# A change to a kernel

A Trainium2 kernel in raw Bass. Each change is traced through the code before it is run; then its result is given, and at the end why.

## The inputs

From the reference program:

~~~python
D_MODEL = 1024
BATCH = 1
SEQ = 256
DEPTH = 2
PLE_DIM = 256
GRID_W = 64
NA_HEADS = 8
NA_HEAD_DIM = 64
NA_ROWS = 8
NA_COLS = 16
NA_BAND = 2 * NA_COLS
NA_NCB = GRID_W // NA_COLS
NA_WIDTH = NA_HEADS * NA_HEAD_DIM
MLA_HEADS = 8
MLA_NOPE = 64
MLA_ROPE = 32
MLA_V = 64
MLA_Q_LORA = 768
MLA_KV_LORA = 256
MLA_WIDTH = MLA_HEADS * MLA_V
ROPE_THETA = 10000.0
Q_BLOCK = 128
N_IN = 3 * NA_WIDTH + MLA_Q_LORA + MLA_KV_LORA + MLA_ROPE + 2 * D_MODEL
D_FF = 2816
N_EXPERTS = 8
TOP_K = 2
D_FF_EXPERT = 3584
N_DENSE = (DEPTH + 1) // 2
N_MOE = DEPTH // 2
DEEPNORM_ALPHA = (2 * DEPTH) ** 0.25
DEEPNORM_BETA = (8 * DEPTH) ** -0.25
LN_EPS = 1e-5
RMS_EPS = 1e-6
MASK_VALUE = -1e30
DEPTH_2 = 1
HEAD_DIM = 64
N_HEADS_A = 4
N_HEADS_C = 4
N_HEADS_D = 4
CONV_CH = 4 * HEAD_DIM
CONV_K = 3
MIX_WIDTH = (N_HEADS_A + N_HEADS_C + N_HEADS_D) * HEAD_DIM + CONV_CH
N_GROUPS = MIX_WIDTH // HEAD_DIM
BLOCK = 128
CMP_LEN = 32
CMP_STRIDE = 16
CMP_HIDDEN = 256
SEL_BLOCK = 64
N_SELECT = 16
def setup_inputs(seed=0):
    out = dict(first_inputs(seed))
    for name, value in second_inputs(seed + 1).items():
        if name != "x":
            out[name + "_2"] = value
    return out
def setup_inputs(seed=0):
    import zlib
    import numpy as np
    out = dict(_drawn_inputs(seed))
    spreads = {}
    factors = {'b_gate': 8.0,
     'q_norm_g': 8.0,
     'w_uq': 2.714,
     'kv_norm_g': 8.0,
     'na_rpb': 8.0,
     'moe_b_router': 3.648,
     'b_gate_2': 8.0,
     'g_q_nsa_2': 8.0,
     'g_k_cmp_2': 8.0,
     'g_k_slc_2': 8.0,
     'g_k_win_2': 8.0,
     'pe_k_cmp_2': 7.783,
     'g_q_dil_2': 8.0,
     'g_k_dil_2': 8.0,
     'g_out_2': 3.729,
     'g_ffn_2': 4.663}
    for name, (base, spread) in spreads.items():
        noise = np.random.default_rng([zlib.crc32(name.encode()), seed]).standard_normal(out[name].shape)
        drawn = base * np.exp(spread * noise) if base else spread * noise
        out[name] = jnp.asarray(drawn.astype(out[name].dtype))
    for name, factor in factors.items():
        out[name] = (out[name] * factor).astype(out[name].dtype)
    return out
~~~

## The kernel

This version passes the check below. Parts that the changes do not touch are left out, as marked.

~~~python
from contextlib import ExitStack
import numpy as np
import concourse.bass as bass
from concourse import mybir
from concourse.alu_op_type import AluOpType as ALU
F32 = mybir.dt.float32
F32R = mybir.dt.float32r
I32 = mybir.dt.int32
U32 = mybir.dt.uint32
ACT = mybir.ActivationFunctionType
AX_X = mybir.AxisListType.X
P = 128
SEQ = 256
QT = SEQ // P
D = 1024
DT = D // P
# ... lines 17 to 33 left out
LAYER_D = QLT + KVLT + 4 + 1 + NOPE_TILES + 2
def rope_row(h):
    return HD * (h % 2) + ROPE * (h // 2 % 2)
FF = 2816
FT = FF // P
EXPERTS, FFE = 8, 3584
# ... lines 40 to 47 left out
FFT2 = 2816 // P
# ... lines 49 to 61 left out
SLOTS, SLOT = 7, 4096
RING = SLOTS - 2
IN_UNITS = 6 + 4 + 8
FIRST_GATE = IN_UNITS - 8
LAT_UNITS = 3
GROUPS_E = FET // 4
CAP = P
PASSES = -(-SEQ // CAP)
# ... lines 70 to 73 left out
        for _ in range(2):
# ... lines 75 to 88 left out
MOE_ORDER = moe_order()
# ... lines 90 to 93 left out
SHORTS = 6
# ... lines 95 to 109 left out
    out, at = {}, 0
# ... lines 111 to 121 left out
def shape_constants():
# ... lines 123 to 164 left out
    past = np.where(key < np.arange(SEQ)[None, None, :], 0.0, MASKED)
    put2("past", np.concatenate([past[:, i, i * P:] for i in range(QT)], axis=1))
    dc = q - (np.arange(N_CMP) * CMP_STRIDE + CMP_LEN - 1)[None, None, :]
    put2("dist_cmp", np.where(dc >= 0, -dc, -far))
    put2("vis_cmp", dc >= 0)
# ... lines 170 to 176 stand in the diff
        def sb(name, shape, dt=F32):
            base_of[name] = -(-nc.sbuf_base // 32) * 32
            return ctx.enter_context(nc.sbuf_tensor(name, shape, dt))
        def parts(name, of, shape, first=0):
            return nc.alloc_sbuf_tensor_at(name, shape, F32R, offset=base_of[of] + 4 * first)
        def sem(name):
            return ctx.enter_context(nc.semaphore(name))
        ring = sb("weight_ring", [P, SLOTS, SLOT])
        x = sb("residual", [P, DT, SEQ])
        z = sb("pre_norm", [P, DT, SEQ])
        work = sb("work", [P, DT, SEQ])
        arena_gate = sb("arena_gate", [P, 4096])
        arena_mla = sb("arena_mla", [P, 4096])
        arena_o = sb("arena_o", [P, 2048])
# ... lines 191 to 193 left out
        std = sb("std", [P, 2, SEQ])
# ... lines 195 to 208 left out
        def tiles(ap, n):
            return ap.rearrange("p (t s) -> p t s", t=n)
# ... lines 211 to 214 left out
        ring_lo = [parts(f"weights_rest{i}", "weight_ring", [P, SLOT], SLOT * i) for i in range(SLOTS)]
# ... lines 216 to 220 left out
        alpha_ident = std[:, 0, 0:P]
        row_stats, row_mean, row_log, row_root = cut(tmp[:, 1, 0:32], [24, 4, 2, 2])
        merged_parts = [parts("merged_short", "arena_mla", [P, DT, SEQ]), parts("merged_rest", "arena_mla", [P, DT, SEQ], 2048)]
        gates = [work, z]
        q_nope, q_rope, k_nope, k_rope = cut(arena_mla, [NOPE_TILES * SEQ, ROPE_TILES * SEQ, NOPE_TILES * SEQ, SEQ])
        q_nope, q_rope, k_nope = tiles(q_nope, NOPE_TILES), tiles(q_rope, ROPE_TILES), tiles(k_nope, NOPE_TILES)
        o_na, o_mla = [tiles(a, 4) for a in cut(arena_o, [1024, 1024])]
        na_bias = arena_bias[:, :].rearrange("p (h j c) -> p h j c", h=NA_H, j=BIAS_ROWS)
        lat, merged = work, work
        k_unturned = z[:, 0, :]
        in_x = [parts(name, "weight_ring", [P, DT, SEQ], SLOT * RING + 2048 * i) for i, name in enumerate(("layer_in_short", "layer_in_rest"))]
# ... lines 232 to 237 stand in the diff
        ff_w = [parts(f"ffn_weights_short{b}", "arena_gate", [P, 2048], 2048 * (1 - b)) for b in range(2)]
        x_tok = arena_bias[:, 0:2048].rearrange("p (t d) -> p t d", t=QT)
        GROUP_W = 4 * CAP
        x_hi = parts("tokens_short", "arena_mla", [P, DT, CAP])
        x_lo = parts("tokens_rest", "arena_mla", [P, DT, CAP], DT * CAP)
        h_hi = parts("hidden_short", "arena_gate", [P, 2, 4, CAP])
        h_lo = parts("hidden_rest", "arena_gate", [P, 2, 4, CAP], 2 * GROUP_W)
        moe_h = arena_o[:, 0:GROUP_W]
        x_rows = arena_o[:, 512:512 + D]
        first_rows = arena_mla[:, 0:D]
        moe_y = arena_bias[:, 2048:2048 + D]
        shorts = [parts(f"expert_short{i}", of, [P, 2048], first) for i, (of, first) in enumerate(
            (("residual", 0), ("arena_gate", 2048), ("work", 0), ("arena_bias", 0), ("probs", 0), ("arena_mla", 2048)))]
        side_rows = nc.alloc_sbuf_tensor_at("side_rows", [P, D], F32, offset=base_of["std"])
        assert base_of["tmp"] == base_of["std"] + 4 * 2 * SEQ
        picked_rows = [x_rows, side_rows[:, :]]
        pick_gate, put_gate = arena_o[:, 1536:1792].rearrange("p (t c) -> p t c", t=QT), arena_o[:, 1792:2048]
# ... lines 255 to 297 left out
        turn_gates = [small[:, 86 + 4 * i:90 + 4 * i] for i in range(PASSES)]
        last_gate, last_place = small[:, 94:96], route[:, 14:16]
        act_ps = [ctx.enter_context(nc.psum_tensor(f"act_ps{i}", [P, 512], F32)) for i in range(2)]
# ... lines 301 to 308 left out
        first_weights, consts_loaded = sem("first_weights"), sem("consts_loaded")
        bias_loaded, bias_masked = sem("bias_loaded"), sem("bias_masked")
        const2_loaded = sem("const2_loaded")
        weights_here = [sem(f"weights_here{i}") for i in range(RING)]
        act_tile_ready, act_tile_done = sem("act_tile_ready"), sem("act_tile_done")
# ... lines 314 to 319 stand in the diff
        in2_x_short, in2_x_split, in2_act_short, in2_dve_short, in2_w_split = (
            sem("in2_x_short"), sem("in2_x_split"), sem("in2_act_short"), sem("in2_dve_short"), sem("in2_w_split"))
        in_x_short, in_x_split, in_w_short, in_w_split = (
            sem("in_x_short"), sem("in_x_split"), sem("in_w_short"), sem("in_w_split"))
        merged_short, merged_split = sem("merged_short"), sem("merged_split")
        act_w_short, pool_w_short, dve_w_short = sem("act_w_short"), sem("pool_w_short"), sem("dve_w_short")
        pool_w_split, dve_w_split = sem("pool_w_split"), sem("dve_w_split")
        ffn_h_short, ffn_h_ready = sem("ffn_h_short"), sem("ffn_h_ready")
# ... lines 328 to 407 left out
        def ffn_units(f_tiles, n):
            a, d, w, units = n.a, n.d, n.w, []
            for i, (kind, g) in enumerate(ffn_order(f_tiles)):
                if kind == "pair":
                    a, d = a + 2, d + 2
                    units += [("w1", n.block + i, 0, g, (act_tile_ready, a)), ("w3", n.block + i, 1, g, (dve_tile_ready, d))]
                else:
                    for c in range(min(4, f_tiles - 4 * g) // 2):
                        w += 1
                        units.append(("w2", n.block + i, c, 2 * g + c, (down_used, w)))
            return units
# ... lines 419 to 440 left out
        ffn_first = [loads_of(plan)]
# ... lines 442 to 461 left out
        for at, (dmas, what) in enumerate(plan):
# ... lines 463 to 470 left out
        total = n
# ... lines 472 to 480 left out
        def in_units(l):
            units = []
            for i in range(IN_UNITS):
# ... lines 484 to 486 left out
                used = (act_tile_ready, a + 2 * (c + 1))
                if i in (2, 3):
                    used = dve_tile_ready, d + 2 * (c + 1)
                elif i == 4:
                    used = values_unit_used, l + 1
                elif i == 5:
                    used = act_tile_ready, a + 2
# ... lines 494 to 555 left out
        block = ctx.enter_context(nc.Block())
        @block.sync
        def _(sp):
            def load(i):
                dmas, _ = blocks[i]
                for dst, src in dmas(ring[:, i % RING, :]):
                    sp.dma_start(dst, src).then_inc(weights_here[i % RING], 16)
            def load_expert_block(e, b, base):
                kind, g = MOE_ORDER[b]
# ... lines 565 to 567 left out
            def load_experts(turn):
# ... lines 569 to 575 left out
                def rest(e):
# ... lines 577 to 616 left out
        def _(pool):
# ... lines 618 to 629 left out
            for l in range(LAYERS):
# ... lines 631 to 635 left out
                for i in POOL_UNITS:
                    block, c, _ = units[i]
# ... lines 638 to 708 left out
        def _(pe):
# ... lines 710 to 716 left out
            def act_bank():
                i = n.a
                n.a += 1
                if i >= 2:
                    pe.wait_ge(act_tile_done, i - 1)
                return act_ps[i % 2]
            def dve_bank():
                i = n.d
                n.d += 1
                if i >= 2:
                    pe.wait_ge(dve_tile_done, i - 1)
# ... lines 728 to 736 left out
            def feature_tiles(what, w, rhs, tile=P, after=None):
                for j in range(w.shape[2] // tile):
                    out = act_bank() if what == "A" else dve_bank()
                    m = product(out[0:tile, 0:SEQ], cols(w, j * tile, (j + 1) * tile), rhs, after=after if j == 0 else None)
                    m.then_inc(act_tile_ready if what == "A" else dve_tile_ready, 1)
# ... lines 742 to 745 left out
            def norm_sum(matrix, src, after=None):
                product(act_bank()[:, 0:SEQ], [matrix] * len(src), src, after=after).then_inc(act_tile_ready, 1)
# ... lines 748 to 801 left out
                            m = nc.tensor.matmul(out_ps[j["at"], p % 2 * SEQ + skip:(p % 2 + 1) * SEQ], j["v"][i], probsT[0:ks, b, i, 0:SEQ - skip],
                                                 start=i == 0, stop=two[0]["causal"] or i == tiles_k - 1, skip_group_check=skip > 0)
# ... lines 804 to 814 left out
            def split_product(out, w, at, x_parts, first_k=0):
                short, rest = w
                steps = short.shape[1]
                for k in range(steps):
                    for i, (a, x_part) in enumerate(((short, 0), (short, 1), (rest, 0))):
                        m = nc.tensor.matmul(out, a[:, k, at], x_parts[x_part][:, first_k + k, :], start=(k == i == 0),
                                             stop=(k == steps - 1 and i == 2))
                return m
# ... lines 823 to 830 left out
            def merged_rows(l, after):
                for u in range(4):
                    block, c, _ = layer_units(l)[u]
                    pe.wait_ge(*layer_unit_split(l, u))
                    short, rest = tiles(ff_w[u % 2][:, :], 4), tiles(ring_lo[block % RING][:, c * 2048:(c + 1) * 2048], 4)
# ... lines 836 to 846 left out
            def ple_rows(l, after, beside=None):
                for i in range(4, 8):
                    block, c, _ = layer_units(l)[i]
                    pe.wait_ge(*layer_unit_split(l, i))
                    short, rest = tiles(ff_w[i % 2][:, :], 4), tiles(ring_lo[block % RING][:, c * 2048:(c + 1) * 2048], 4)
                    if c == 0:
                        banks = [act_bank(), act_bank()]
                    for r, bank in enumerate(banks):
                        for k in range(4):
                            if i < 6 and r == 0:
                                pe.wait_ge(*after(4 * c + k))
                            for p, (a, w) in enumerate(((0, short), (1, short), (0, rest))):
                                m = nc.tensor.matmul(bank[:, :], ff_x[a][:, 4 * c + k, r * P:(r + 1) * P], w[:, k, :],
                                                     start=(c == k == p == 0), stop=(c == 1 and k == 3 and p == 2))
                        if c:
                            m.then_inc(act_tile_ready, 1)
# ... lines 863 to 867 left out
            def turn_x(l):
                for i in range(QT):
                    for half in range(2):
                        bank = act_bank()
# ... lines 872 to 877 stand in the diff
                banks = [act_bank(), act_bank()]
# ... lines 879 to 887 stand in the diff
                units = ffn_units(f_tiles, n)
                for u, (kind, block, c, pair, _) in enumerate(units):
                    pe.wait_ge(ffn_w_split, n.unit + u + 1)
                    half = slice(c * 2048, (c + 1) * 2048)
                    short, rest = ff_w[u % 2][:, :], ring_lo[block % RING][:, half]
                    if kind == "w2":
                        pe.wait_ge(ffn_h_ready, n.pair + pair + 1)
                        short, rest = tiles(short, 2), tiles(rest, 2)
                        for b in range(4):
                            r, half = slice(b // 2 * P, (b // 2 + 1) * P), slice(b % 2 * 512, (b % 2 + 1) * 512)
                            for k in range(2):
                                for i, (w, h) in enumerate(((short, 0), (short, 1), (rest, 0))):
                                    m = nc.tensor.matmul(acc_ps[b][:, :], ff_h[h][:, pair % 4, k, r], w[:, k, half],
                                                         start=(pair == k == i == 0 and not after), stop=(2 * pair + k == f_tiles - 1 and i == 2),
                                                         skip_group_check=True)
                            if 2 * pair + 2 == f_tiles and b < 3:
                                m.then_inc(acc_ready, 1)
                        m.then_inc(down_used, 1)
                        n.w += 1
                    else:
                        short, rest = tiles(short, DT), tiles(rest, DT)
                        if u == 0 and after:
                            first_gate_tiles((short, rest), after)
                            turned_residual(3, const("ident"))
                            continue
# ... lines 913 to 919 stand in the diff
                n.pair += f_tiles // 2
            def experts(turn):
                base = EXPERTS * turn
                def tokens(it, rows=x_rows):
# ... lines 924 to 927 left out
                def up(it, kind, g, c):
                    u = moe_unit_of(kind, g, c)
                    slot, half = unit_half(u)
                    bank = act_ps[kind == "w3"]
                    if c == 0 and g >= 1:
                        pe.wait_ge(moe_silu_done if kind == "w1" else moe_h_full, it * GROUPS_E + g)
                    if kind == "w1" and g == 0:
                        pe.wait_ge(moe_x_ready, 2 * it + c + 1)
                    pe.wait_ge(*rest_ready(u, it))
                    short, rest = tiles(shorts[u % SHORTS][:, :], 4), tiles(ring_lo[slot][:, half], 4)
# ... lines 938 to 948 left out
                def down(it, g, c):
# ... lines 950 to 956 left out
                    short, rest = tiles(shorts[u % SHORTS][:, :], 2), tiles(ring_lo[slot][:, half], 2)
# ... lines 958 to 990 left out
                else:
                    pe.wait_ge(first_rows_here, 16)
                    tokens(0, first_rows)
                    pe.wait_ge(act_tile_done, n.a)
                    pe.wait_ge(dve_tile_done, n.d)
# ... lines 996 to 1014 left out
            def first_pieces(k):
                if k == DT // 2:
                    pe.wait_ge(weights_here[0], 32)
                return x_here[k // (DT // 2)], 16
            for l in range(LAYERS):
# ... lines 1020 to 1025 left out
                def in_weights(i):
                    block, c, _ = in_units(l)[i]
# ... lines 1028 to 1031 left out
                for i in range(-LAT_UNITS if l else 0, 0):
                    w = in_weights(i)
                    for j in range(2):
                        split_product(dve_bank()[:, 0:SEQ], w, slice(j * P, (j + 1) * P), in_x).then_inc(dve_tile_ready, 1)
                if l:
                    n.block += 2
                for i in range(4):
                    w = in_weights(i)
                    for j in range(2):
                        bank = act_bank() if i < 2 else dve_bank()
                        split_product(bank[:, 0:SEQ], w, slice(j * P, (j + 1) * P), in_x)\
                            .then_inc(act_tile_ready if i < 2 else dve_tile_ready, 1)
# ... lines 1044 to 1052 left out
                for c in range(2):
                    short, rest = in_weights(4 + c)
                    for i in range(QT):
# ... lines 1056 to 1059 left out
                        if c:
                            m.then_inc(act_tile_ready, 1)
# ... lines 1062 to 1066 left out
                for i in (6, 7, 8):
                    w = in_weights(i)
                    for j in range(2):
                        split_product(act_bank()[:, 0:SEQ], w, slice(j * P, (j + 1) * P), lat_x).then_inc(act_tile_ready, 1)
                w = in_weights(9)
                n.block += 3
                for j in range(NOPE_TILES):
                    split_product(dve_bank()[:, 0:SEQ], w, slice(j * P, (j + 1) * P), lat_x, first_k=QLT).then_inc(dve_tile_ready, 1)
# ... lines 1075 to 1135 left out
                        nc.tensor.matmul(bank[:, 0:8], const("before"), sel[:, 0, 0:EXPERTS], start=True, stop=True)
# ... lines 1137 to 1171 left out
            def in2_unit(u):
                block, c, _ = in2_units[u]
# ... lines 1174 to 1235 left out
            def turn_hidden():
                pe.wait_ge(act_tile_done, n.a)
                for at in hid_at:
# ... lines 1239 to 1242 left out
                    m.then_inc(act_tile_ready, 1)
            def compressed():
                w2_k, w2_v = [tiles(a, 2) for a in cut(arena_bias[:, CONST2_N:CONST2_N + 6 * HD], [4 * HD, 2 * HD])]
                pe.wait_ge(act_tile_done, n.a)
                bank = act_bank()
                product(bank[:, 0:N_CMP], k_tiles(w2_k, 2), [hid[:, i, :] for i in range(2)])
                product(bank[0:N_CMP, HD:2 * HD], [hid[:, 2 + i, :] for i in range(2)], k_tiles(w2_v, 2)).then_inc(act_tile_ready, 1)
            mix_w = []
            def mix(group, js):
# ... lines 1252 to 1255 left out
                for j in js:
                    for i in range(2):
# ... lines 1258 to 1260 left out
                        m = nc.tensor.matmul(mix_ps[j // 2][:, j % 2 * SEQ:(j % 2 + 1) * SEQ], mix_w[j // 4][:, k, j % 4 * P:(j % 4 + 1) * P],
                                             work[:, k, :], start=first and i == 0 and j % 2 == 0, stop=last and i == 1,
                                             skip_group_check=True)
                    if last and j % 2:
                        m.then_inc(mix_ready, 1)
            def split_mix(group, js, u):
# ... lines 1267 to 1270 left out
                short, rest = tiles(mix_w_parts[u], 4), tiles(ring_lo[block % RING][:, c * 2048:(c + 1) * 2048], 4)
                for j in js:
                    for i in range(2):
                        for p, (w, part) in enumerate(((short, 0), (short, 1), (rest, 0))):
                            m = nc.tensor.matmul(mix_ps[j // 2][:, j % 2 * SEQ:(j % 2 + 1) * SEQ],
                                                 w[:, 2 * group + i - 4 * c, j % 4 * P:(j % 4 + 1) * P], mix_x[group][part][:, i, :],
                                                 start=first and i == p == 0 and j % 2 == 0, stop=last and i == 1 and p == 2,
                                                 skip_group_check=True)
                    if last and j % 2:
                        m.then_inc(mix_ready, 1)
            def side(p):
# ... lines 1282 to 1304 left out
                elif p == 6:
# ... lines 1306 to 1308 left out
                    pe.wait_ge(dve_tile_done, n.d - 1)
                    mix(GROUP_CONV, range(2 - 2 * held, 4 - 2 * held))
                    pe.wait_ge(dve_tile_done, n.d)
# ... lines 1312 to 1331 left out
        def _(act):
            n = Counts()
            def ready():
                i = n.a
                n.a += 1
                act.wait_ge(act_tile_ready, i + 1)
                return act_ps[i % 2]
            def read(out, func, rows=slice(0, P), width=SEQ, **kw):
                bank = ready()
                nc.scalar.activation(out, bank[rows, 0:width], func, **kw).then_inc(act_tile_done, 1)
# ... lines 1342 to 1345 left out
            def inverse_root_of_sum(two, scale, eps, done):
                read(two[:, 0, :], ACT.Ln, bias=const(eps), scale=scale)
                act.wait_ge(act_tile_done, n.a)
# ... lines 1349 to 1364 left out
            def attention(first, pairs, fill, between=None):
# ... lines 1366 to 1377 left out
                def copy(a):
# ... lines 1379 to 1383 left out
                    nc.scalar.activation(probsT[0:ks, a % 2, :, :].rearrange("p t s -> p (t s)")[:, 0:width],
                                         turn_ps[0:ks, 0:width], ACT.Copy).then_inc(probsT_copied, 1)
                for p in range(pairs + 1):
# ... lines 1387 to 1391 left out
                        copy(at - 1)
                        if between:
                            between(p, 1)
                    if p < pairs:
# ... lines 1396 to 1408 stand in the diff
            def expert_short(it, u, free=True):
                slot, half = unit_half(u)
                b = u // 2
                if u % 2 == 0:
# ... lines 1413 to 1415 left out
                nc.scalar.activation(shorts[u % SHORTS][:, :], ring[:, slot, half], ACT.Copy).then_inc(moe_w_short, 1)
            def load_rows(e, turn):
                act.dma_start(x_rows[:, :], rows_in.rearrange("(n r) d -> n r d", r=CAP)[PASSES * e + turn]).then_inc(x_rows_here, 16)
            def tokens_short(q, half):
                act.wait_ge(x_rows_turned, q + 1)
                nc.scalar.activation(x_hi[:, 4 * half:4 * half + 4, :].rearrange("p k s -> p (k s)"),
                                     job_ps[half][:, 0:GROUP_W], ACT.Copy).then_inc(moe_x_short, 1)
            def experts(turn):
                base = EXPERTS * turn
                def silu(it, g):
                    act.wait_ge(moe_unit_done, it * UNITS + (moe_unit_of("w1", g, 1) + 1))
                    nc.scalar.activation(moe_h[0:CAP, :], act_ps[0][0:CAP, 0:GROUP_W], ACT.Silu).then_inc(moe_silu_done, 1)
# ... lines 1428 to 1431 left out
                def one(it, e, last):
                    nc.scalar.activation(silu_table[:, 0:1], const("one"), ACT.Silu)
                    for u in range(UNITS):
# ... lines 1435 to 1446 left out
                        if u == UNITS - 1 and last:
                            nc.scalar.activation(moe_y[0:CAP, 0:512], dve_ps[0][0:CAP, :], ACT.Copy).then_inc(last_y[0], 1)
# ... lines 1449 to 1471 left out
            def latent_short(l, i):
                block, c, _ = in_units(l)[i]
# ... lines 1474 to 1482 left out
            for l in range(LAYERS):
# ... lines 1484 to 1486 left out
                act.wait_ge(dve_tile_done, d_tiles + QLT + KVLT)
# ... lines 1488 to 1494 left out
                def in_short(i):
                    block, c, _ = in_units(l)[i]
# ... lines 1497 to 1515 left out
                def gate_tiles(p):
                    for s in (2 * p, 2 * p + 1):
                        read(gates[s // DT][:, s % DT, :], ACT.Identity, bias=param("b_gate")[:, l * 16 + s:l * 16 + s + 1])
                        if p + 2 < layer_pairs:
                            block, c, _ = in_units(l)[FIRST_GATE + p + 2]
# ... lines 1521 to 1523 left out
                            nc.scalar.activation(tiles(in_w[p % 2][:, :], DT)[:, :, at], tiles(ring[:, block % RING, half], DT)[:, :, at],
                                                 ACT.Copy).then_inc(gate_w_short, 1)
                attention(layer_pairs * l, layer_pairs, gate_tiles)
                act.wait_ge(act_tile_done, n.a)
                for g in gates:
                    nc.scalar.activation(g[:, :, :], g[:, :, :], ACT.Sigmoid).then_inc(merge_gates_ready, 1)
                nc.scalar.activation(alpha_ident, const("ident"), ACT.Copy, scale=ALPHA).then_inc(alpha_ready, 1)
                units = layer_units(l)
                def short_w(i):
                    block, c, _ = units[i]
# ... lines 1534 to 1539 left out
                d_ln = d_tiles + LAYER_D + 2 * DT
                def embedding(*js):
                    for j in js:
                        read(embedded[j % 2][:, j // 2 * 512:(j // 2 + 1) * 512], ACT.Copy, width=512)
# ... lines 1544 to 1551 left out
                def gate_rows(j):
                    read(ple_gates[l][:, j % 2, j // 2 * 512:(j // 2 + 1) * 512], ACT.Sigmoid, width=512)
                if l == 0:
                    for j in range(4):
                        gate_rows(j)
                    for i in range(QT):
# ... lines 1558 to 1564 stand in the diff
                        for half in range(2):
                            read(x_tok[:, i, half * 512:(half + 1) * 512], ACT.Copy, width=512)
                    act.wait_ge(routed, 1)
                    nc.scalar.activation(route[:, 2:4], route[:, 0:2], ACT.Exp).then_inc(exp_gap, 1)
                    act.wait_ge(act_tile_done, n.a)
                    nc.scalar.activation(z_rows, x_tok, ACT.Copy, scale=ALPHA).then_inc(rows_scaled, 1)
# ... lines 1571 to 1604 left out
            def rooted(a, done):
                act.wait_ge(act_tile_done, n.a)
# ... lines 1607 to 1612 left out
            def in2_short(u):
                block, c, _ = in2_units[u]
# ... lines 1615 to 1632 left out
            def stick_logs(pair):
                act.wait_ge(dve_tile_done, d_stick + 2 * pair + 2)
# ... lines 1635 to 1642 left out
            def stick_exp(pair):
                act.wait_ge(dve_tile_done, d_stick + 6 + 2 * pair)
# ... lines 1645 to 1648 left out
            def mix_short(u):
                block, c = mix_units[u]
                act.wait_ge(*weights_landed(block))
                nc.scalar.activation(mix_w_parts[u], ring[:, block % RING, c * 2048:(c + 1) * 2048], ACT.Copy).then_inc(mix_w_short, 1)
# ... lines 1653 to 1655 left out
            def side(p):
# ... lines 1657 to 1660 left out
                elif p == 1:
                    act.wait_ge(act_tile_done, n.a)
# ... lines 1663 to 1673 left out
                elif p == 3:
# ... lines 1675 to 1677 left out
                    nc.scalar.activation(gu[:, :, 2:2 + SEQ], tiles(bank[:, :], 2), ACT.Copy).then_inc(act_tile_done, 1)
# ... lines 1679 to 1685 left out
                elif p == 5:
# ... lines 1687 to 1691 left out
                    nc.scalar.activation(v_cmp[0:N_CMP, :], bank[0:N_CMP, HD:2 * HD], ACT.Copy).then_inc(act_tile_done, 1)
                    act.wait_ge(act_tile_done, n.a)
# ... lines 1694 to 1698 left out
                elif p == 6:
                    act.wait_ge(dve_tile_done, d_stick + 9)
# ... lines 1701 to 1717 left out
            first_block = ffn_first[1]
            def ffn_short(u):
                act.wait_ge(*weights_landed(first_block))
                nc.scalar.activation(ff_w[u][:, :], ring[:, first_block % RING, u * 2048:(u + 1) * 2048], ACT.Copy).then_inc(ffn_w_short, 1)
# ... lines 1722 to 1724 left out
            ffn_short(1)
            for i, (j0, j1) in enumerate(LAST_STEPS):
                act.wait_ge(x_mixed, i + 1)
                square(z[:, j0:j1, :], x[:, j0:j1, :], x_mixed_squared)
            mix_root()
# ... lines 1730 to 1736 stand in the diff
            n = Counts()
            V = nc.vector
            def ready():
                i = n.d
                n.d += 1
                dve.wait_ge(dve_tile_ready, i + 1)
                return dve_ps[i % 2]
# ... lines 1744 to 1747 left out
            def copy(out, rows=slice(0, P), width=SEQ):
                V.tensor_copy(out, ready()[rows, 0:width]).then_inc(dve_tile_done, 1)
# ... lines 1750 to 1761 left out
            def second_norm(l, summed):
                for b in range(4):
                    dve.wait_ge(*summed(b))
                    V.tensor_tensor(row_part(b), row_part(b), acc_ps[b][:, :], ALU.add).then_inc(z_ready, 1)
# ... lines 1766 to 1784 left out
            def split_x(l, j):
                if j < DT:
                    dve.wait_ge(x_ready, 2 * DT * l + j + 1)
                    V.tensor_copy(ff_x[0][:, j, :], x[:, j, :]).then_inc(ffn_x_short, 1)
# ... lines 1789 to 1796 left out
            def attention(first, pairs, between=None, fill=None, ahead=None):
                def maxima(a):
# ... lines 1799 to 1826 left out
                    V.tensor_scalar(neg_max[:, b, :], rinv[:, b, :], -(j["slope"] or 1.0), None, ALU.mult).then_inc(max_ready, 1)
# ... lines 1828 to 1847 left out
                def output(p):
# ... lines 1849 to 1851 left out
                    if j["add"]:
                        dve.wait_ge(out_copied, p)
                        V.tensor_tensor(j["out"], j["out"], src, ALU.add).then_inc(out_copied, 1)
                    else:
                        V.tensor_copy(j["out"], src).then_inc(out_copied, 1)
                for p in range(pairs + 1):
                    at = 2 * (first + p)
                    if p < pairs:
# ... lines 1860 to 1864 left out
                            between(p)
                        normalise(at)
                        normalise(at + 1)
                        if fill:
# ... lines 1869 to 1875 stand in the diff
            def split_in_w(l, i):
                units = in_units(l)
                block, c, _ = units[i]
                dve.wait_ge(*weights_landed(block))
# ... lines 1880 to 1882 left out
                V.tensor_copy(in_w[i % 2][:, :], ring[:, block % RING, half]).then_inc(in_w_short, 1)
                dve.wait_ge(in_w_short, 6 * l + i + 1)
                V.tensor_tensor(ring_lo[block % RING][:, half], ring[:, block % RING, half], in_w[i % 2][:, :], ALU.subtract)\
                    .then_inc(in_w_split, 1)
            def in_rest(l, i):
                block, c, _ = in_units(l)[i]
# ... lines 1889 to 1891 left out
                V.tensor_tensor(ring_lo[block % RING][:, half], ring[:, block % RING, half], in_w[i % 2][:, 0:width], ALU.subtract)\
                    .then_inc(in_w_split, 1)
            def latent_rest(l, i):
                block, c, _ = in_units(l)[i]
                half = slice(c * 2048, (c + 1) * 2048)
                dve.wait_ge(lat_w_short, 6 * l + i + LAT_UNITS + 1)
                V.tensor_tensor(ring_lo[block % RING][:, half], ring[:, block % RING, half], in_w[i % 2][:, :], ALU.subtract)\
                    .then_inc(in_w_split, 1)
            def gate_rest(l, p):
                block, c, _ = in_units(l)[FIRST_GATE + p]
                dve.wait_ge(gate_w_short, 12 * l + 2 * (p - 1))
                half = slice(c * 2048, (c + 1) * 2048)
                V.tensor_tensor(ring_lo[block % RING][:, half], ring[:, block % RING, half], in_w[p % 2][:, :], ALU.subtract)\
                    .then_inc(in_w_split, 1)
            def split_layer_w(l, i):
                units = layer_units(l)
                block, c, _ = units[i]
                dve.wait_ge(*weights_landed(block))
                dve.wait_ge(*units[i - 2][2])
                half = slice(c * 2048, (c + 1) * 2048)
                V.tensor_copy(ff_w[i % 2][:, :], ring[:, block % RING, half]).then_inc(dve_w_short, 1)
                dve.wait_ge(dve_w_short, layer_unit_split(l, i)[1])
# ... lines 1914 to 1955 stand in the diff
                return at
            def router():
                bank = ready()
                V.tensor_tensor(logits, tiles(bank[:, 0:16], QT),
                                param("router_b").unsqueeze(1).to_broadcast([P, QT, 8]), ALU.add).then_inc(dve_tile_done, 1)
                dve.wait_ge(dve_tile_done, n.d)
# ... lines 1962 to 1974 left out
                V.tensor_tensor(sel[:, :, :], onehot[:, 0], onehot[:, 1], ALU.add).then_inc(sel_ready, 1)
# ... lines 1976 to 1978 left out
                V.tensor_reduce(route[:, 12:13], bank[:, 16:24], AX_X, ALU.max).then_inc(dve_tile_done, 1)
                dve.wait_ge(dve_tile_done, n.d)
# ... lines 1981 to 2000 left out
            def experts(turn):
                base = EXPERTS * turn
                def hidden(it, g):
                    dve.wait_ge(moe_silu_done, it * GROUPS_E + (g + 1))
                    dve.wait_ge(moe_unit_done, it * UNITS + (moe_unit_of("w3", g, 1) + 1))
# ... lines 2006 to 2011 left out
                def last_rows(it, u):
# ... lines 2013 to 2020 left out
                    if u in ROWS_SUMMED:
# ... lines 2022 to 2024 left out
                        V.scalar_tensor_tensor(own, x_rows, g[:, i:i + 1], own, ALU.mult, ALU.add).then_inc(y_weighed, 1)
# ... lines 2026 to 2052 left out
                dve.wait_ge(moe_unit_done, (base + EXPERTS) * UNITS)
# ... lines 2054 to 2235 left out
            def in2_rest(u):
                block, c, _ = in2_units[u]
# ... lines 2238 to 2292 left out
            def split_group(i, group):
                short, rest = mix_x[group]
# ... lines 2295 to 2383 left out
def lay_out(inputs):
# ... lines 2385 to 2392 left out
    parts = {
# ... lines 2394 to 2440 left out
~~~

## The check

Each version is built for the chip and then run in the instruction-level simulator with its race detector on. The run must end, and the outputs must be finite and agree with the reference within bounds. A version can fail by a data race, a semaphore race, a deadlock, NaN or inf, wrong values, a read of memory that it has not written, or a refusal by the build. The simulator fills memory that was never written with NaN and refuses most reads of bytes that still belong to an earlier tile.

## Change 1, to the kernel above

~~~diff
--- before.py
+++ after.py
@@ -170,7 +170,7 @@
     return c, c2
 class Counts:
     def __init__(self):
-        self.a = self.d = self.w = self.m = self.u = self.block = self.unit = self.pair = self.step = 0
+        self.ffn = self.a = self.d = self.w = self.m = self.u = self.block = self.unit = self.pair = self.step = 0
 def build(nc, t):
     with ExitStack() as ctx:
         base_of = {}
@@ -232,6 +232,9 @@
         lat_x = [parts("latents_short", "arena_o", [P, DT, SEQ]), parts("latents_rest", "probs", [P, DT, SEQ])]
         in_w = [parts(f"layer_weights_short{b}", "weight_ring", [P, 2048], SLOT * (RING + 1) + 2048 * b) for b in range(2)]
         ff_silu = arena_mla[:, 2048:3072].rearrange("p (b s) -> p b s", b=2)
+        assert base_of["arena_o"] == base_of["work"] + 5 * 4 * DT * SEQ
+        ff_x_both = parts("ffn_in_both", "work", [P, 6, DT * SEQ])[:, 0:6:5, :]
+        ff_up = std[:, :, :].rearrange("p t s -> p (t s)")
         ff_x = [parts("ffn_in_short", "work", [P, DT, SEQ]), parts("ffn_in_rest", "arena_o", [P, DT, SEQ])]
         ff_h = [parts("ffn_hidden_short", "arena_mla", [P, 4, 2, SEQ]), parts("ffn_hidden_rest", "probs", [P, 4, 2, SEQ])]
         assert base_of["probsT"] == base_of["probs"] + 4 * QT * 2 * SEQ
@@ -314,6 +317,7 @@
         dve_tile_ready, dve_tile_done = sem("dve_tile_ready"), sem("dve_tile_done")
         down_used = sem("down_used")
         ffn_w_short, ffn_w_split = sem("ffn_w_short"), sem("ffn_w_split")
+        ffn_next_short, ffn_silu_done, ffn_h_full = sem("ffn_next_short"), sem("ffn_silu_done"), sem("ffn_h_full")
         ffn_x_short, ffn_x_split = sem("ffn_x_short"), sem("ffn_x_split")
         gate_w_short = sem("gate_w_short")
         values_unit_used, lat_short_ready, lat_w_short = sem("values_unit_used"), sem("lat_short_ready"), sem("lat_w_short")
@@ -872,6 +876,16 @@
                         for k in range(4):
                             m = nc.tensor.transpose(bank[:, k * P:(k + 1) * P], x[:, 4 * half + k, i * P:(i + 1) * P], const("ident"))
                         m.then_inc(act_tile_ready, 1)
+            def half_terms(bank, w, at, k):
+                short, rest = w
+                both = ff_x_both[:, :, k * SEQ:(k + 1) * SEQ]
+                if k:
+                    nc.tensor.matmul(bank[:, 0:SEQ], rest[:, k, at], ff_x[0][:, k, :], start=False, stop=False, skip_group_check=True)
+                m = nc.tensor.matmul(tiles(bank[:, :], 2), short[:, k, at], both, start=k == 0, stop=k == DT - 1,
+                                     skip_group_check=k > 0)
+                if k == 0:
+                    nc.tensor.matmul(bank[:, 0:SEQ], rest[:, k, at], ff_x[0][:, k, :], start=False, stop=False, skip_group_check=True)
+                return m
             def first_gate_tiles(w, after):
                 for b in range(3):
                     turned_residual(b, const("ident"))
@@ -879,9 +893,7 @@
                 for k in range(DT):
                     pe.wait_ge(*after(k))
                     for j, bank in enumerate(banks):
-                        for i, (a, x_part) in enumerate(((w[0], 0), (w[0], 1), (w[1], 0))):
-                            m = nc.tensor.matmul(bank[:, 0:SEQ], a[:, k, j * P:(j + 1) * P], ff_x[x_part][:, k, :],
-                                                 start=(k == i == 0), stop=(k == DT - 1 and i == 2))
+                        m = half_terms(bank, w, slice(j * P, (j + 1) * P), k)
                         if k == DT - 1:
                             m.then_inc(act_tile_ready, 1)
             def swiglu(f_tiles, after):
@@ -913,7 +925,8 @@
                         for j in range(2):
                             at = slice(j * P, (j + 1) * P)
                             bank = act_bank() if kind == "w1" else dve_bank()
-                            m = split_product(bank[:, 0:SEQ], (short, rest), at, ff_x)
+                            for k in range(DT):
+                                m = half_terms(bank, (short, rest), at, k)
                             m.then_inc(act_tile_ready if kind == "w1" else dve_tile_ready, 1)
                 n.block += len(ffn_order(f_tiles))
                 n.unit += len(units)
@@ -1396,13 +1409,21 @@
                         exp(at)
                         exp(at + 1)
                         fill(p)
-            def swiglu(f_tiles, clear=False):
-                for f in range(f_tiles):
-                    if f % 2 == 0 and n.pair >= 2:
-                        act.wait_ge(ffn_h_ready, n.pair - 1)
-                    n.pair += f % 2
-                    read(ff_silu[:, f // 2 % 2, f % 2 * SEQ:(f % 2 + 1) * SEQ], ACT.Silu)
-                    if clear and f < EXPERTS * PASSES:
+            def swiglu(units, clear=False):
+                for u, (kind, _, _, pair, used) in enumerate(units):
+                    if u + 2 < len(units):
+                        _, block, c, _, _ = units[u + 2]
+                        act.wait_ge(weights_here[block % RING], 32 * (block // RING + 1))
+                        act.wait_ge(*used)
+                        nc.scalar.activation(ff_w[u % 2][:, :], ring[:, block % RING, c * 2048:(c + 1) * 2048], ACT.Copy)\
+                            .then_inc(ffn_next_short, 1)
+                    if kind != "w1":
+                        continue
+                    n.a += 2
+                    act.wait_ge(act_tile_done, n.a)
+                    h = ff_silu[:, pair % 2, :]
+                    nc.scalar.activation(h, h, ACT.Silu).then_inc(ffn_silu_done, 1)
+                    for f in (2 * pair, 2 * pair + 1) if clear and 2 * pair < EXPERTS * PASSES else ():
                         group = slice(f * CAP, (f + 1) * CAP)
                         act.dma_start(rows_in[group, :], clear_rows).then_inc(rows_cleared, 16)
                         act.dma_start(rows_out[group, :], clear_rows).then_inc(rows_cleared if f else y_stored, 16)
@@ -1558,7 +1579,9 @@
                         for half in range(2):
                             read(z_rows[:, i, half * 512:(half + 1) * 512], ACT.Copy, width=512, scale=ALPHA)
                     act.wait_ge(rows_clear, 1)
-                    swiglu(FT, True)
+                    at = Counts()
+                    at.a, at.d, at.block = n.a, d_ln, ffn_first[0]
+                    swiglu(ffn_units(FT, at), True)
                     d_tiles = d_ln + FT
                 else:
                     for i in range(QT):
@@ -1730,7 +1753,9 @@
             for j in range(DT):
                 act.wait_ge(rms_ready, DT + j + 1)
                 nc.scalar.activation(ff_x[0][:, j, :], z[:, j, :], ACT.Copy).then_inc(ffn_x_short, 1)
-            swiglu(FFT2)
+            at = Counts()
+            at.a, at.d, at.w, at.block = n.a, total.d - FFT2, total.w - FFT2 // 2, first_block
+            swiglu(ffn_units(FFT2, at))
             assert n.a == total.a
         @block.vector
         def _(dve):
@@ -1869,7 +1894,14 @@
                             fill(p)
                     if p:
                         output(first + p - 1)
+            def halves_of(bank):
+                return bank[:, :].rearrange("p (h s) -> p s h", h=2)
             a_tiles = [0]
+            def act_ready():
+                i = a_tiles[0]
+                a_tiles[0] += 1
+                dve.wait_ge(act_tile_ready, i + 1)
+                return act_ps[i % 2]
             def act_tiles(k):
                 a_tiles[0] += k
                 dve.wait_ge(act_tile_done, a_tiles[0])
@@ -1914,42 +1946,53 @@
                 V.tensor_tensor(ring_lo[block % RING][:, half], ring[:, block % RING, half], ff_w[i % 2][:, :], ALU.subtract)\
                     .then_inc(dve_w_split, 1)
             def split_w(units, u):
-                if u >= len(units):
-                    return
                 _, block, c, _, _ = units[u]
                 dve.wait_ge(weights_here[block % RING], 32 * (block // RING + 1))
-                if u >= 2:
-                    dve.wait_ge(*units[u - 2][4])
                 half = slice(c * 2048, (c + 1) * 2048)
                 V.tensor_copy(ff_w[u % 2][:, :], ring[:, block % RING, half]).then_inc(ffn_w_short, 1)
                 rest_of_w(units, u)
             def rest_of_w(units, u):
+                if u >= len(units):
+                    return
                 _, block, c, _, _ = units[u]
                 half = slice(c * 2048, (c + 1) * 2048)
-                dve.wait_ge(ffn_w_short, n.unit + u + 1)
+                if u < 2:
+                    dve.wait_ge(ffn_w_short, n.ffn * 2 + u + 1)
+                else:
+                    dve.wait_ge(ffn_next_short, n.unit + u - 1)
                 V.tensor_tensor(ring_lo[block % RING][:, half], ring[:, block % RING, half], ff_w[u % 2][:, :], ALU.subtract)\
                     .then_inc(ffn_w_split, 1)
             def swiglu(units):
                 w_first = [sem_value for kind, _, _, pair, (_, sem_value) in units if kind == "w2" and pair == 0][0]
                 for u, (kind, _, _, pair, _) in enumerate(units):
+                    h = ff_silu[:, pair % 2, :]
                     if kind == "w1":
-                        n_act = 2
+                        if n.pair >= 2:
+                            dve.wait_ge(ffn_h_ready, n.pair - 1)
+                        for j in range(2):
+                            bank = act_ready()
+                            V.tensor_reduce(h[:, j * SEQ:(j + 1) * SEQ], halves_of(bank), AX_X, ALU.add).then_inc(act_tile_done, 1)
                     elif kind == "w3":
-                        act_tiles(n_act)
-                        h = ff_silu[:, pair % 2, :]
+                        if n.pair >= 1:
+                            dve.wait_ge(ffn_h_full, n.pair)
                         for j in range(2):
-                            part = h[:, j * SEQ:(j + 1) * SEQ]
-                            V.tensor_tensor(part, ready()[:, 0:SEQ], part, ALU.mult).then_inc(dve_tile_done, 1)
+                            bank = ready()
+                            V.tensor_reduce(ff_up[:, j * SEQ:(j + 1) * SEQ], halves_of(bank), AX_X, ALU.add).then_inc(dve_tile_done, 1)
                         dve.wait_ge(dve_tile_done, n.d)
+                        n.pair += 1
+                        dve.wait_ge(ffn_silu_done, n.pair)
+                        V.tensor_tensor(h, ff_up, h, ALU.mult).then_inc(ffn_h_full, 1)
+                    rest_of_w(units, u + 2)
+                    if kind == "w3":
                         if pair >= 4:
                             dve.wait_ge(down_used, w_first + pair - 4)
                         short, rest = [a[:, pair % 4].rearrange("p f s -> p (f s)") for a in ff_h]
+                        dve.wait_ge(ffn_h_full, n.pair)
                         V.tensor_copy(short, h).then_inc(ffn_h_short, 1)
-                        n.pair += 1
                         dve.wait_ge(ffn_h_short, n.pair)
                         V.tensor_tensor(rest, h, short, ALU.subtract).then_inc(ffn_h_ready, 1)
-                    split_w(units, u + 2)
-                n.unit += len(units)
+                n.unit += len(units) - 2
+                n.ffn += 1
             def counts(block):
                 at = Counts()
                 at.a, at.d, at.w, at.block = a_tiles[0], n.d, n.w, block
~~~

### Trace

1. The hunks in order.
- `Counts` gains `ffn`.
- New views: `ff_x_both` (on `work`, shape [P, 6, 2048], rows 0 and 5), `ff_up` (all of `std`, 512 columns), and an assert on `base_of["arena_o"]`.
- New semaphores `ffn_next_short`, `ffn_silu_done`, `ffn_h_full`.
- PE: `half_terms` writes all 512 columns of a bank; `first_gate_tiles` and `swiglu` call it.
- ACT `swiglu`: loops over units, copies `ff_w[u % 2]` for unit u+2, runs Silu in place on `ff_silu`, no longer reads `act_ps`.
- Two ACT callers build `at` with a, d, (w), block.
- DVE: `halves_of`, `act_ready`; `split_w` loses two guards; `rest_of_w` waits on `ffn_w_short` or `ffn_next_short`; `swiglu` reduces both banks, writes `ff_up`, multiplies; `n.unit` grows by `len(units) - 2`.

2. Does the assert hold? `work` is 8·256·4 = 8192 bytes, `arena_gate` 16384, `arena_mla` 16384, allocated in a row: 40960. The assert asks 5·4·8·256 = 40960, which agrees. Row 5 starts 5·2048 elements in, at `arena_o`, where `ff_x[1]` lies; row 0 is `ff_x[0]`. The step of 10240 elements fits 16 bits and is below the tensor's row of 12288, so it stays inside the partition as the Trainium skill's "SBUF — State Buffer" requires. `both` is [P, 2, 256], 512 moving columns, and the output [P, 2, 256] is one 2 KiB bank. The writers of those bytes use the names `ffn_in_short` and `ffn_in_rest`; the Trainium skill does not say whether an alias under another name is refused, so nothing is concluded from it.

3. Accumulation in `half_terms`. k = 0: short × both with `start=True` clears the bank's bits and writes columns 0–511; then rest × `ff_x[0]` adds to 0–255. k = 1..7: rest adds to 0–255, short adds to 0–511. Columns 0–255 hold short·x0 + rest·x0, columns 256–511 short·x1; the reduce over `h` sums the three old terms. At k = 7 the returned `m` is the last matmul. The Trainium skill's "TensorE: Matmul & The Clock Gate" states that matmuls end in program order, so `act_tile_ready` covers the whole group. The values are right.

4. Bank handover. DVE now reads `act_ps` after `act_ready()` and raises `act_tile_done` twice per w1; `a_tiles` grows by 2, as `act_tiles(2)` made it. ACT adds `n.a += 2`, so `n.a == total.a` is kept. Could `act_tile_done` be met by mixed increments? The lines before each DVE `swiglu` are left out. PE's `act_bank` for tile i+2 waits for done ≥ i+1, which limits how far the counts can cross.

5. `ff_w` copies on ACT. At unit u, ACT waits `used` of u, so PE is finished with `ff_w[u % 2]`; PE began u only after `ffn_w_split` ≥ u+1, so DVE's subtract reading that buffer is complete. Copy for u+2 is increment number u+1; DVE's `rest_of_w(units, u + 2)` waits `n.unit + (u+2) - 1` = u+1. In the second FFN `n.unit` is len−2, the number of ACT copies made. `ffn_w_short`: first FFN waits 1, 2; second 3, 4, met by ACT's `ffn_short`. PE still sees `len(units)` increments of `ffn_w_split` per FFN.

6. The `used` values. First FFN: `at.w` is 0 and `at.d` is `d_ln`, consistent with `d_tiles = d_ln + FT`. Earlier increments of `down_used` outside `swiglu` are not printed. Second FFN: `total.w - 11` and `total.d - 22`; f_tiles = 22 gives w2 units 2+2+2+2+2+1 = 11, which matches.

7. Deadlock? `ffn_order` is left out; each "pair" gives w1 then w3. ACT at w1 (u): waits PE u, copies u+2, waits DVE's reduces, runs Silu. DVE at w1: reduces, then `rest_of_w(u+2)` needs the copy, already issued. DVE at w3 (u+1): reduces, waits Silu, multiplies, `rest_of_w(u+3)` needs ACT's copy, which of PE's units needs none after u+1. If u+2 is a w2, PE waits `ffn_h_ready` of its pair; DVE raises that at the end of that pair's own w3 unit, which comes before u+2 and does not depend on PE u+2. The `down_used` wait for pair−4 refers to an earlier w2, in the same unit position as before. No cycle forms.

8. `ff_silu[:, pair % 2]`. Trips with global `n.pair` N: at w1 with N = 2, DVE waits `ffn_h_ready` ≥ 1, the last read by pair 0 of slot 0. ACT's Silu waits `act_tile_done` ≥ n.a, both reduces. The multiply waits `ffn_silu_done` ≥ N+1. The copy waits `ffn_h_full` ≥ N+1, the subtract `ffn_h_short`. At the start of the second FFN N = 11, pair 0, slot 0, last used by pair 10 whose subtract is increment 11, while the wait asks only 10. Is that open? PE's last w2 (pair 10) waits `ffn_h_ready` ≥ 11, and DVE's `act_ready` waits on a later PE matmul, so the subtract precedes the reduce through PE. At second-FFN pair 2 (N = 13) the wait is 12, which is pair 0's subtract.

9. `ff_up` on `std`. Within the loop the reduce waits `ffn_h_full` ≥ N, the previous multiply, and the multiply waits `dve_tile_done` ≥ n.d. Is `std` live on entry? `alpha_ident = std[:, 0, 0:P]` is overwritten by the first w3. The printed `turned_residual` calls in this path use `const("ident")`; with `after` they are issued on PE at u = 0, before the w3 matmuls that release DVE's write. The first FFN's residual comes from `z_rows` scaled by ALPHA on ACT. Other PE readers of `alpha_ident` are left out; layer 1 rewrites it before `alpha_ready`. Norm roots may sit in `std` (lines left out); their readers produce the `ff_x` tiles, all eight of which PE consumes before the first w3 bank is ready. `side_rows` on the same bytes belongs to the experts, between the two FFNs.

10. Clearing DMAs. `EXPERTS * PASSES` = 16; pairs 0..7 give f = 0..15, the same set and semaphores as before.

11. Removed waits. DVE's `units[u - 2][4]` wait moved to ACT as `used`; ACT's `ffn_h_ready` wait moved to DVE, the new writer; `act_tiles` is replaced by `ffn_silu_done`. Is the `weights_here` wait on ACT ambiguous? 32·(block // 5 + 1) is the full count for that slot, the expression DVE used; the refill waits on PE's use of the slot, which follows ACT's copy through `ffn_w_split`. On ACT the copy and the Silu touch disjoint buffers. Each reduce has one PSUM input and an fp32 SBUF output, legal on VectorE.

12. Weighing. No printed line yields a certain fault. The riskiest new accesses are DVE's write of `ff_up` over `std`, ordered by `dve.wait_ge(dve_tile_ready, i + 1)` behind PE's earlier reads, and the slot-0 reuse across FFNs, closed by `pe.wait_ge(ffn_h_ready, n.pair + pair + 1)`. Remaining doubt lies in unprinted users of `std` and the alias name. The forecast is a pass.

Verdict before the run: it passes the check (chance of passing: 66 in 100).

### Result

The version read memory that it had not written, or went out of bounds.

~~~text
RuntimeError: Attempt to read data for sbuf tensor ffn_in_both_64 (id: 39) accessed memory that's potentially conflicting with
  - ffn_in_short_65 (line 181, 
~~~

## Trying a fix

The message, which is cut after `line 181,`, names a read through `ffn_in_both` of bytes held by `ffn_in_short`. Step 2 saw the two names but drew no conclusion. In `half_terms` the moving operand `both` comes from `ff_x_both`, declared by change 1 as its own tensor on `work`. ACT and DVE still write those bytes through `ff_x[0]`, which is `ffn_in_short`, as in `split_x`; `ff_x[1]`, or `ffn_in_rest`, is exposed in the same way. The overlay has the right address but a foreign owner, so the read is refused. The repair must give writers and readers one tensor. Cutting `ff_x` out of `ff_x_both` does this for every printed use at once; renaming only the matmul operand cannot, since one operand spans both halves. The other new views, `ff_up` included, are written before they are read under one name.

~~~diff
--- before.py
+++ after.py
@@ -236,5 +236,5 @@
         ff_x_both = parts("ffn_in_both", "work", [P, 6, DT * SEQ])[:, 0:6:5, :]
         ff_up = std[:, :, :].rearrange("p t s -> p (t s)")
-        ff_x = [parts("ffn_in_short", "work", [P, DT, SEQ]), parts("ffn_in_rest", "arena_o", [P, DT, SEQ])]
+        ff_x = [tiles(ff_x_both[:, i, :], DT) for i in range(2)]
         ff_h = [parts("ffn_hidden_short", "arena_mla", [P, 4, 2, SEQ]), parts("ffn_hidden_rest", "probs", [P, 4, 2, SEQ])]
         assert base_of["probsT"] == base_of["probs"] + 4 * QT * 2 * SEQ
~~~

Row 0 starts at `work` and row 1 of the view lies 10240 elements on, at `arena_o`, so `ff_x` keeps its bytes, shape and dtype while all its accesses now carry the name `ffn_in_both`. No space is added. The risk is that the stepped view is judged by its whole span, which covers `arena_gate` and `arena_mla`, or that a fault in the shared `act_tile_done` count or in `std` was hidden. A pass is somewhat more likely than not. Chance of passing: 66 in 100.

The patched version stopped with an error in the simulator.

~~~text
RuntimeError: Attempt to read from psum tensor act_ps0 but that data is in the middle of an accumulation group. 
~~~

### A second try, on top of the first

The ownership error is gone and a second fault that it hid now shows: `act_ps0` is read while its accumulation group is still open. In `half_terms` the k = 0 product of `short` has `skip_group_check=k > 0` false, so it opens a tracked group over all 512 columns. Every later product skips the tracking, including the one at k = 7 with `stop=True`. The stop therefore very likely closes nothing, and the first `V.tensor_reduce` meets an open group. The printed attention products fit this reading: where later ones skip, the first already carries a stop; `mix` skips from start to stop. A group that a tracked start leaves open needs a tracked stop. All eight `short` products write the same 512 columns, so they can form one fully checked group; dropping their skip strengthens the check. Only `rest`, on half the bank, keeps it. Both banks' callers share this helper.

~~~diff
--- before.py
+++ after.py
@@ -882,6 +882,5 @@
                 if k:
                     nc.tensor.matmul(bank[:, 0:SEQ], rest[:, k, at], ff_x[0][:, k, :], start=False, stop=False, skip_group_check=True)
-                m = nc.tensor.matmul(tiles(bank[:, :], 2), short[:, k, at], both, start=k == 0, stop=k == DT - 1,
-                                     skip_group_check=k > 0)
+                m = nc.tensor.matmul(tiles(bank[:, :], 2), short[:, k, at], both, start=k == 0, stop=k == DT - 1)
                 if k == 0:
                     nc.tensor.matmul(bank[:, 0:SEQ], rest[:, k, at], ff_x[0][:, k, :], start=False, stop=False, skip_group_check=True)
~~~

The tracked products now run start, six middles, stop over one region, and the stop comes last at k = 7 before the counter rises. The `rest` products stay inside that open group and still add to columns 0 to 255, so the values do not change. Remaining risks are a tracker that objects to the untracked products between, the mixed ACT and DVE increments of `act_tile_done`, and unprinted users of `std`. None is shown to fail, so a pass is more likely. Chance of passing: 77 in 100.

The patched version passed the check.

The pass confirms that the shared name and the tracked `short` products satisfy both checks; the patched version was not run on a chip. The first patch keeps the addresses and the second changes only the group check's bookkeeping, so both quiet the check while the program does the same as before. No overlap or part of the change is given up. That untracked products ignore `stop` is borne out, not tested alone.

## Why change 1 failed

Two rules decide the case. The check's description says that most reads of bytes which still belong to an earlier tile are refused; the message shows that the simulator applies this to a second name on the same bytes. Before the change, `ff_x` served writers and readers alike.

The second rule is borne out by the runs: a matmul with `skip_group_check=True` does not close a group that a tracked matmul opened. A stop has to be tracked where the start was, unless that start carries a stop itself. Before the change, the tile products in `split_product` and `first_gate_tiles` skipped nothing, so start and stop were both tracked.

Only the checker objects to either. The addresses agree and `pe.wait_ge(*after(k))` precedes the reads in `first_gate_tiles`. The accumulation is governed by the start at k = 0, and on trn2 the stop flag has no observable effect. A chip would likely compute the same values before and after the patches (not run).

The trace in hindsight. Step 2 stood on the first fault and left it, with "nothing is concluded from it". It checked that the addresses match and did not apply the check's rule on ownership of bytes. The printed code showed it: `ffn_in_both` is a fresh `alloc_sbuf_tensor_at`, it appears only as `both` in `half_terms`, and no printed line writes it.

Step 12 listed "the alias name" as remaining doubt, yet ranked `ff_up` over `std` as riskiest, although the alias read comes before the first w3 reduce. Its opening sentence, "No printed line yields a certain fault", is false: the printed `ff_x_both` and `ff_x` lines together with `both` yield the refused read.

Step 3 followed the sums correctly but did not ask which matmuls the group check tracks. The mismatch was printed: a start without the skip, and a stop with it. The printed attention line was a hint: its `stop` is set from the first product on when `causal` holds, and its later products appear to skip only then, though the line that sets `skip` is left out.

The arithmetic of step 2 (40960 bytes, step 10240, row 12288) recounts correctly. The `ff_up` write and the slot-0 reuse stand unchanged in the patched version.

To carry over. When a change allocates a new named SBUF tensor over existing bytes in order to read them in another shape, check that the writers write under that same name. If they still use the old names, the simulator refuses most reads under the new one, a matmul operand's as here included, even though addresses and waits are right. Check also that the matmul which closes an accumulation group is tracked by the group check whenever the one that opens it is and does not carry a stop itself.
